# A change to a kernel

A Trainium2 kernel in raw Bass. Each change is traced through the code before it is run; then its result is given, and at the end why.

## The inputs

From the reference program:

~~~python
D_MODEL = 1024
BATCH = 1
SEQ = 512
DEPTH = 1
N_META = 16
EPS = 1e-6
POOL_WINDOWS = (2, 4, 8, 16)
N_POOL_GROUPS = 4
D_POOL = D_MODEL // 2
POOL_GROUP = D_POOL // N_POOL_GROUPS
N_HEADS = 8
D_LAT = D_MODEL // 8
N_IDX_HEADS = 8
D_IDX = 32
INDEX_SCALE = (N_IDX_HEADS ** -0.5) * (D_IDX ** -0.5)
ATTN_SCALE = D_LAT ** -0.5
Q_BLOCK = 128
TOP_K_MAX = 256
D_CONV = D_MODEL // 2
CONV_WIDTH = 3
N_BRANCH = 3
D_FF = -(-8 * D_MODEL // (3 * 256)) * 256
SPLITS = (D_POOL, N_HEADS * D_LAT, D_LAT, N_IDX_HEADS * D_IDX, D_IDX,
          N_IDX_HEADS, D_CONV, D_CONV, D_CONV, N_BRANCH * D_MODEL)
N_IN = sum(SPLITS)
PLE_DIM = 256
HEAD_DIM = 64
FOX_HEADS = 8
SB_HEADS = 8
FOX_WIDTH = FOX_HEADS * HEAD_DIM
SB_WIDTH = SB_HEADS * HEAD_DIM
D_FF_2 = 2816
FORGET_BIAS_INIT = 2.0
IN_SIZES = (FOX_WIDTH, FOX_WIDTH, FOX_WIDTH, FOX_HEADS, SB_WIDTH, SB_WIDTH, SB_WIDTH, D_MODEL, D_MODEL)
IN_WIDTH = 3 * FOX_WIDTH + FOX_HEADS + 3 * SB_WIDTH + 2 * D_MODEL
def setup_inputs(seed=0):
    out = dict(first_inputs(seed))
    for name, value in second_inputs(seed + 1).items():
        if name != "x":
            out[name + "_2"] = value
    return out
def setup_inputs(seed=0):
    import zlib
    import numpy as np
    out = dict(_drawn_inputs(seed))
    spreads = {}
    factors = {'b_gate': 8.0,
     'kv_norm_g': 3.856,
     'ffn1_norm_2': 2.801,
     'forget_bias_2': 45.992,
     'q_norm_2': 8.0,
     'k_norm_2': 8.0,
     'ffn2_norm_2': 3.363,
     'ple_norm_2': 54.576}
    for name, (base, spread) in spreads.items():
        noise = np.random.default_rng([zlib.crc32(name.encode()), seed]).standard_normal(out[name].shape)
        drawn = base * np.exp(spread * noise) if base else spread * noise
        out[name] = __import__('jax').numpy.asarray(drawn.astype(out[name].dtype))
    for name, factor in factors.items():
        out[name] = (out[name] * factor).astype(out[name].dtype)
    return out
~~~

## The kernel

This version passes the check below. Parts that the changes do not touch are left out, as marked.

~~~python
from contextlib import ExitStack
import concourse.bass as bass
from concourse import mybir
F32 = mybir.dt.float32
F32R = mybir.dt.float32r
ACT = mybir.ActivationFunctionType
ALU = mybir.AluOpType
AX = mybir.AxisListType
P = 128
D = 1024
DK = D // P
T = 512
META = 16
TM = T + META
HALF = TM // 2
ROW = 576
QB = T // P
CH = 2048
CW = CH // DK
EPS = 1e-6
HEADS = 8
D_LAT = 128
ATTN_SCALE = D_LAT ** -0.5
D_IDX = 32
INDEX_SCALE = HEADS ** -0.5 * D_IDX ** -0.5
TOP_K = T // 4
D_FF = 2816
FK = D_FF // P
HEAD_DIM = 64
DOWN_K = (8, 8, 6)
NEG = -1.0e30
UNITS = 4
TAKEN = -3.0e38
O_U, O_Q, O_C, O_QI, O_KI, O_CB, O_CC, O_CU, O_G = 0, 512, 1536, 1664, 1920, 1960, 2472, 2984, 3496
KW = D_IDX + HEADS
S_FQ, S_FK, S_FV, S_FL, S_SQ, S_SK, S_SV, S_GF, S_GS = 0, 512, 1024, 1536, 1544, 2056, 2568, 3080, 4104
C_LAT, C_QI, C_Q, C_U, C_CC, C_CU, C_CB, C_AC, C_GB, C_WB, C_O = 0, 1, 2, 6, 8, 10, 12, 14, 26, 30, 34
C_F = (38, 72, 135)
C_D = (60, 94, 157)
C_FQ, C_FK, C_FL, C_FV, C_SQ, C_SK, C_SV, C_GF, C_GS, C_MX, C_O2 = 106, 108, 110, 111, 113, 115, 117, 119, 123, 127, 131
C_PG, C_PP, N_CHUNKS = 169, 173, 174
V_N1, V_N2, V_FIN, V_F1, V_MX, V_F2, V_PL, V_BG, V_PS, V_CW, V_KV, V_QN, V_KN, V_ROWS, V_FP = (
    0, 8, 16, 24, 32, 40, 48, 56, 80, 84, 96, 97, 98, 99, 99)
STEPS, _n = [], 0
for _third in range(84):
    _k = 1 if _third < 40 or _third % 3 != 1 and _third < 82 else 0
    STEPS.append(range(_n, _n + _k))
    _n += _k
PAIRED = 2 * HEADS
SCORED = PAIRED * QB
DSA_STEPS = {6 + n * 54 // (QB * HEADS + QB - 1): n for n in range(QB * HEADS + QB)}
SCORES = [(q, h, k0, min(k0 + w, META + P * (q + 1)))
          for q in range(QB) for w in [META + P * (q + 1) if q < QB - 1 else HALF]
          for h in range(HEADS) for k0 in range(0, META + P * (q + 1), w)]
SCORE_LEAD = 4
# ... lines 56 to 61 stand in the diff
    return t[:, n, :] if isinstance(n, int) else t[:, bass.ds(n, 1), :].rearrange("p o t -> p (o t)")
def col(t, n):
    return t[:, n:n + 1] if isinstance(n, int) else t[:, bass.ds(n, 1)]
def build(nc, I, out):
    with ExitStack() as ctx:
        def sb(name, shape, dt=F32):
            return ctx.enter_context(nc.sbuf_tensor(name, shape, dt))
        def sem(name):
            return ctx.enter_context(nc.semaphore(name))
        hT = sb("hT", [P, DK, TM])
        vec = sb("vec", [P, V_ROWS + DK])
        xh = sb("xh", [P, DK, ROW], F32R)
        xl = sb("xl", [P, DK, ROW], F32R)
        eps = sb("eps", [P, 1])
        m8 = sb("m8", [P, 8])
        raw = sb("raw", [P, 2, CH])
        whi = sb("whi", [P, 2, CH], F32R)
        wlo = sb("wlo", [P, 2, CH], F32R)
        rs = sb("rs", [P, TM])
        rt = sb("rt", [P, TM])
        sq = sb("sq", [P, TM])
        ssum_start = (nc.sbuf_base + 31) // 32 * 32
        ssum = sb("ssum", [P, TM])
        ident = sb("ident", [P, P])
        identr = sb("identr", [P, P], F32R)
        ones = sb("ones", [P, P])
        causalr = sb("causalr", [P, P], F32R)
        strictr = sb("strictr", [P, P], F32R)
        first_start = (nc.sbuf_base + 31) // 32 * 32
        onesblk = sb("onesblk", [P, P])
        causal = sb("causal", [P, P])
        strict = sb("strict", [P, P])
        wi = sb("wi", [P, QB, HEADS])
        rest = sb("rest", [P, 3 * HEADS * QB])
        nmx = sb("nmx", [P, QB * HEADS])
        den = sb("den", [P, QB * HEADS])
        rden = sb("rden", [P, QB * HEADS])
        rtok = sb("rtok", [P, QB])
        fbias = sb("fbias", [8, 1])
        arena_cols = 27648
        lead = (128 - (nc.sbuf_base + 31) // 32 * 32) % 256 // 4
        if lead:
            sb("pad", [P, lead])
        start = (nc.sbuf_base + 31) // 32 * 32
        arena = sb("arena", [P, arena_cols])
        def at(name, off, shape, dt=F32):
            n = 1
            for s in shape[1:]:
                n *= s
            assert off + n <= arena_cols, name
            return nc.alloc_sbuf_tensor_at(name, shape, dt, offset=start + 4 * off)
# ... lines 113 to 116 left out
        cT = at("cT", 0, [P, TM])
        ctok = at("ctok", 528, [P, QB + 1, P])
# ... lines 119 to 122 left out
        al = at("al", 9472, [P, 4, T], F32R)
        coh = at("coh", 11520, [P, 4, T], F32R)
        col_ = at("col_", 13568, [P, 4, T], F32R)
        cl = at("cl", 15616, [P, TM])
        kw = at("kw", 16144, [KW, TM])
        qst = at("qst", 7424, [3 * D_IDX, HEADS, T], F32R)
        kst = at("kst", 11520, [3 * D_IDX, TM], F32R)
        qih = at("qih", 12048, [P, 2, T], F32R)
        qiT = at("qiT", 17200, [P, 2, T])
        rc = at("rc", 19280, [P, TM])
        u = at("u", 19808, [P, 4, TM])
        pooled = at("pooled", 15616, [P, 4, T])
        win = at("win", 17664, [P, 2, TM])
        cc = at("cc", 18720, [P, 4, TM])
        cv = [at("cv0", 20832, [P, TM])[:], at("cv1", 24432, [P, TM])[:]]
        cy = at("cy", 21360, [P, 4, T])
        pwt = at("pwt", 23408, [P, 4, P])
        co = at("co", 23920, [P, T])
        msum = at("msum", 15616, [P, DK, T])
        atl = at("atl", 7424, [P, HEADS, T], F32R)
        pT = at("pT", 11520, [P, QB + 1, T])
        lm = at("lm", 14080, [P, 2, TM])
        pr = at("pr", 23808, [P, 2, TM])
        gb = at("gb", 19712, [P, DK, T])
        mh = at("mh", 11520, [P, DK, T], F32R)
        ml = at("ml", 15616, [P, DK, T], F32R)
        qF = at("qF", 0, [P, 4, T])
        kF = at("kF", 2048, [P, 4, T])
        qS = at("qS", 4096, [P, 4, T])
        kS = at("kS", 6144, [P, 4, T])
        yfh = at("yfh", 0, [P, 4, T], F32R)
        yfl = at("yfl", 2048, [P, 4, T], F32R)
        ysh = at("ysh", 4096, [P, 4, T], F32R)
        ysl = at("ysl", 6144, [P, 4, T], F32R)
        vF = at("vF", 8192, [P, QB, HEADS, P], F32R)
        qt1 = [at(f"qt1{z}", 12288 + 2048 * z, [P, T], F32R) for z in range(2)]
        qt2 = [at(f"qt2{z}", 12800 + 2048 * z, [P, T], F32R) for z in range(2)]
        kt1 = [at(f"kt1{z}", 13312 + 2048 * z, [P, T], F32R) for z in range(2)]
        kt2 = [at(f"kt2{z}", 13824 + 2048 * z, [P, T], F32R) for z in range(2)]
        vS = [at("vS0", 12288, [P, QB, 4, P], F32R), at("vS1", 16384, [P, QB, 4, P], F32R)]
        qs = at("qs", 18432, [P, 4, T])
        fpTh = at("fpTh", 18432, [P, QB, T], F32R)
        fpTl = at("fpTl", 20480, [P, QB, T], F32R)
        rtq = at("rtq", 22528, [P, 4, T])
        pu = at("pu", 22528, [P, UNITS, T])
        sel = at("sel", 24576, [P, HEADS, P])
        rest_of = at("rest_of", 24576, [P, 2, T])
        fz = at("fz", 25600, [8, T])
        ft = at("ft", 26112, [8, T])
        fF = at("fF", 26624, [8, T])
        fFs = at("fFs", 27136, [8, T], F32R)
# ... lines 174 to 179 stand in the diff
        m2l = at("m2l", 20480, [P, DK, T], F32R)
        sg = at("sg", 0, [P, DK, T])
        pTh = at("pTh", 4096, [P, 2, T], F32R)
        pTl = at("pTl", 5120, [P, 2, T], F32R)
        ptT = at("ptT", 7168, [P, 2, T])
        ps = ctx.enter_context(nc.psum_tensor("ps", [P, 8, 512], F32))
        raw_in = [sem("raw_in0"), sem("raw_in1")]
        raw_taken = sem("raw_taken")
        w_hi = sem("w_hi")
        w_lo = sem("w_lo")
        hi_part, lo_part = sem("hi_part"), sem("lo_part")
        tile_done = sem("tile_done")
        acc_free = sem("acc_free")
        consts, ones_done = sem("consts"), sem("ones_done")
        x_in = [sem(f"x_in{n}") for n in range(DK)]
        lat_in, lat_hi, lat_lo = [sem("lat_in0"), sem("lat_in1")], sem("lat_hi"), sem("lat_lo")
        vec_in, misc_in = sem("vec_in"), sem("misc_in")
        hq_ln = sem("hq_ln")
        sq_done, ssum_done, xh_done, x_split = sem("sq_done"), sem("ssum_done"), sem("xh_done"), sem("x_split")
        ss_done, rt_done, rs_done = sem("ss_done"), sem("rt_done"), sem("rs_done")
        dve_seq = sem("dve_seq")
        act_seq = sem("act_seq")
# ... lines 202 to 207 stand in the diff
            sem("csq_done"), sem("css_done"), sem("crt_done"), sem("c_done"), sem("c_turned"), sem("ctok_done"))
        pooled_done, mix_done, ah_done, a_split = sem("pooled_done"), sem("mix_done"), sem("ah_done"), sem("a_split")
        co_done, coh_done, co_split = sem("co_done"), sem("coh_done"), sem("co_split")
        sig_done, mul_done, m_done, mh_done, m_split = (
            sem("sig_done"), sem("mul_done"), sem("m_done"), sem("mh_done"), sem("m_split"))
        silu_done, h_done, h_hi, h_split = sem("silu_done"), sem("h_done"), sem("h_hi"), sem("h_split")
        xn_done, gain_done = sem("xn_done"), sem("gain_done")
        sq2_done, ssum2_done, ms2_done, rt2_done = sem("sq2_done"), sem("ssum2_done"), sem("ms2_done"), sem("rt2_done")
        att = {k: {n: sem(f"{k}_{n}") for n in (
            "lg_ready", "mx_done", "lg_read", "exp_done", "p_ready", "pt_ready", "pt_copy_a", "pt_copy_d", "pv_ready", "hi_done",
            "y_split", "st_hi", "st_lo", "st_dup0", "st_dup1", "o_half", "y_sum")} for k in ("dsa", "fox", "sb")}
        hq_done, hq_ss, hq_rt, hq_out = sem("hq_done"), sem("hq_ss"), sem("hq_rt"), sem("hq_out")
        rtok_turned, rtok_done = sem("rtok_turned"), sem("rtok_done")
        fz_done, ft_done, f_done, f_hi, f_rows, f_lo = (
            sem("fz_done"), sem("ft_done"), sem("f_done"), sem("f_hi"), sem("f_rows"), sem("f_lo"))
        v_hi, st_zero = sem("v_hi"), sem("st_zero")
        p_in, ph_done, p_split = sem("p_in"), sem("ph_done"), sem("p_split")
        o_done, o_out = sem("o_done"), sem("o_out")
        def bank(c, t):
            return 2 * t if isinstance(c, int) and (C_GB <= c < C_WB or C_SQ <= c < C_MX) else 4 * (c % 2) + 2 * t
        def n_cols(c):
            if c == C_LAT:
                return DK * (P + KW)
            if c == C_FL:
                return DK * HEADS
            for d in C_D:
                if d <= c < d + 12 and (c - d) % 3 == 2:
                    return DOWN_K[2] * CW
            return CH
        def raw_level(c, per, i):
            return lin(32 * (c // 2 + c % 2), 16 * per, i)
        def score_bank(n):
            return 2 * (n % 4) + 1
        def turn_bank(n):
            return 5 - n % 2
        def out_bank(h):
            return 7 - h % 2
        def values_of(h):
            return vF[:, :, h, :] if h < HEADS else vS[(h - HEADS) // 4][:, :, h % 4, :]
        def outputs_of(i):
            return (yfh[:, i, :], yfl[:, i, :]) if i < 4 else (ysh[:, i - 4, :], ysl[:, i - 4, :])
        def near(h):
            return slice(HEAD_DIM * (h % 2), HEAD_DIM * (h % 2) + HEAD_DIM)
        def far(h):
            return slice(HEAD_DIM * (1 - h % 2), HEAD_DIM * (1 - h % 2) + HEAD_DIM)
        def part_rows(part):
            return (0, 3, 6, DK)[part], (0, 3, 6, DK)[part + 1]
        def stacked_at(n):
            return (n + 6) // QB if n % QB == 2 and n + 6 < SCORED else None
        kin = "(k p) n -> p k n"
        w1 = I["w_in"][0].rearrange(kin, p=P)
# ... lines 259 to 261 left out
        def _(sp):
            def slot(c, k, w):
                return raw[:, c % 2, 0:k * w].rearrange("p (k n) -> p k n", k=k)
            def load(c, parts, per=0, i=None):
# ... lines 266 to 268 left out
                for dst, src in parts:
                    sp.dma_start(dst, src).then_inc(raw_in[c % 2], 16)
# ... lines 271 to 392 left out
        def _(pool):
            pool.memset(ident[:], 0.0).then_inc(consts, 1)
# ... lines 395 to 399 left out
            pool.affine_select(out=ident[:], in_=ident[:], compare_op=ALU.not_equal, fill=1.0, base=0, **tri).then_inc(consts, 1)
# ... lines 401 to 405 left out
            def low(c, per=0, i=None):
                n = n_cols(c) // 4
                pool.wait_ge(w_hi, lin(c + 1, per, i))
                for part in range(4):
                    cs = slice(n * part, n * part + n)
                    ins = pool.tensor_tensor(wlo[:, c % 2, cs], raw[:, c % 2, cs], whi[:, c % 2, cs].bitcast(F32), ALU.subtract)
# ... lines 412 to 435 left out
            for z, first in enumerate((0, 32, 64, 96)):
                pool.wait_ge(consts, 12 + z)
                pool.affine_select(out=sel[:], in_=sel[:], compare_op=ALU.not_equal, fill=1.0, base=-first,
# ... lines 439 to 449 left out
            def low_of_part(c, part):
# ... lines 451 to 456 left out
                for z in range(2):
                    cs = slice(CW * k0 + half * z, CW * k0 + half * z + half)
                    ins = pool.tensor_tensor(wlo[:, c % 2, cs], raw[:, c % 2, cs], whi[:, c % 2, cs].bitcast(F32), ALU.subtract)
# ... lines 460 to 496 left out
        def _(pe):
            def passes(o, s, w_of, xhi, xlo, first, last):
                pe.matmul(o, w_of(whi), xhi, start=first, stop=False)
# ... lines 500 to 504 left out
            def chunk(c, hi, lo, per=0, i=None, X=None, full=(False, False), widths=(P, P), between=None, steps=None, ready=None):
# ... lines 506 to 510 left out
                for t in range(2):
# ... lines 512 to 516 left out
                    for k in range(DK):
# ... lines 518 to 524 left out
                        if full[t]:
                            for z in range(2):
                                cs = slice(HALF * z, HALF * z + HALF)
                                mm = passes(ps[0:m, b + z, 0:HALF], s, w_of, hi[:, k, cs], lo[:, k, cs], k == 0, k == DK - 1)
                        else:
                            cs = slice(0, T) if hi.shape[2] == T else slice(META, TM)
                            mm = passes(ps[0:m, b, :], s, w_of, hi[:, k, cs], lo[:, k, cs], k == 0, k == DK - 1)
                        if k == DK - 1:
                            mm.then_inc(tile_done, 1)
# ... lines 534 to 538 left out
            def norm_sums(S, c):
                pe.wait_ge(ssum_done, 9 * (S + 1))
                if S == 0:
                    for z in range(2):
                        mm = pe.matmul(ps[:, 5 + 2 * z, 0:HALF], ones[:], ssum[:, HALF * z:HALF * z + HALF], start=True, stop=True)
                else:
                    mm = pe.matmul(ps[:, bank(c + 1, 0) + 1, :], ones[:], ssum[:, META:TM], start=True, stop=True)
                if S == 2:
                    pe.wait_ge(ssum2_done, 9)
                    mm = pe.matmul(ps[:, bank(c + 1, 1) + 1, :], ones[:], ssum2, start=True, stop=True)
                mm.then_inc(ss_done, 1)
            def pair(c, hi_a, lo_a, hi_b, lo_b, per, i, second_ready=None):
                s = c % 2
                pe.wait_ge(w_lo, lin(c + 1, per, i))
                for t in range(2):
                    pe.wait_ge(acc_free, lin(2 * (c - 2) + t + 1, 2 * per, i))
                    for z, (h, l) in enumerate(((hi_a, lo_a), (hi_b, lo_b))):
                        if z and second_ready is not None:
                            pe.wait_ge(att["fox"]["y_split"], second_ready)
                        for k in range(4):
                            o = CW * (4 * z + k) + P * t
                            mm = passes(ps[:, bank(c, t) + z, :], s, lambda wt: wt[:, s, o:o + P],
                                        h[:, k, :], l[:, k, :], k == 0, k == 3)
                    mm.then_inc(tile_done, 1)
            def ffn(f, S, X):
# ... lines 564 to 567 left out
                    for j in range(2):
                        chunk(c + 2 + j, xh, xl, 2, i)
                c = C_D[f]
                with pe.Fori(0, 2) as i:
                    for j in range(2):
                        for r, kn in enumerate(DOWN_K):
                            cr, k0 = c + 3 * j + r, sum(DOWN_K[:r])
                            pe.wait_ge(w_lo, lin(cr + 1, 6, i))
                            if j == 0:
                                pe.wait_ge(h_split, FK * f + k0 + kn)
                            for t in range(2):
                                if r == 0:
                                    pe.wait_ge(acc_free, lin(2 * (c - 2 + j) + t + 1, 4 * j + 2 * t + 6, i))
                                for k in range(kn):
                                    o = CW * k + P * t
                                    mm = passes(ps[:, bank(c + j, t), :], cr % 2, lambda wt: wt[:, cr % 2, o:o + P],
                                                fh[:, k0 + k, :], fl[:, k0 + k, :], r == 0 and k == 0, r == 2 and k == kn - 1)
                                mm.then_inc(tile_done, 1)
            pe.wait_ge(consts, 9)
            chunk(C_LAT, xh, xl, X=0, full=(True, True), widths=(P, KW))
            chunk(C_QI, xh, xl, steps=lambda t, k: norm_sums(0, C_QI) if (t, k) == (0, 5) else None)
            def latent_sums():
                pe.wait_ge(csq_done, 1)
                for z in range(2):
                    mm = pe.matmul(ps[:, 5 + 2 * z, 0:HALF], ones[:], sq[:, HALF * z:HALF * z + HALF], start=True, stop=True)
                mm.then_inc(css_done, 1)
                for q in range(QB):
                    mm = pe.transpose(ps[:, 1, HEADS * q:HEADS * q + HEADS], kw[D_IDX:KW, META + P * q:META + P * q + P],
                                      ident[D_IDX:KW, D_IDX:KW])
                mm.then_inc(wi_turned, 1)
            chunk(C_Q, xh, xl, between=latent_sums)
            def score(n):
                q, h, k0, k1 = SCORES[n]
                if n >= 4:
                    pe.wait_ge(score_acc, n - 3)
                pe.matmul(ps[:, score_bank(n), 0:k1 - k0], qst[:, h, P * q:P * q + P], kst[:, k0:k1],
                          start=True, stop=True).then_inc(s_ready, 1)
            for j in range(3):
                def run(t, k):
                    n = DK * (2 * j + t) + k - SCORE_LEAD
                    if n == 0:
                        pe.wait_ge(qst_dup, 16)
                        pe.wait_ge(qst_lo, 4)
                        pe.wait_ge(ks_dup, 16)
                        pe.wait_ge(ks_lo, 1)
                        pe.wait_ge(wi_done, 1)
                        pe.wait_ge(crt_done, 1)
                    if 0 <= n < len(SCORES):
                        score(n)
                chunk(C_Q + 1 + j, xh, xl, steps=run)
            def turn_latents():
# ... lines 619 to 626 stand in the diff
            for c in range(C_U + 1, C_CB):
                chunk(c, xh, xl, full=(True, True))
            chunk(C_CB, xh, xl)
            def mix_pools():
                pe.wait_ge(misc_in, 32)
                pe.wait_ge(acc_free, 2 * C_CB)
                for g in range(4):
                    pe.wait_ge(pooled_done, g + 1)
                    pe.matmul(ps[:, 2 * g + 1, :], pwt[:, g, :], pooled[:, g, :], start=True, stop=True).then_inc(mix_done, 1)
            chunk(C_CB + 1, xh, xl, between=mix_pools)
            with pe.Fori(0, 2) as i:
                for q in range(2):
                    c = C_AC + 3 * q
                    chunk(c, xh, xl, 6, i)
                    chunk(c + 1, xh, xl, 6, i)
                    if q == 0:
                        pe.wait_ge(a_split, 4)
                        pe.wait_ge(co_split, 4)
                    pair(c + 2, ah, al, coh, col_, 6, i)
            def attention(A, read, scores, key_tiles, value_piece, bank_left, extra=0):
                def qk(n):
                    if n >= 2:
                        pe.wait_ge(A[read], n - 1)
                    scores(n).then_inc(A["lg_ready"], 1)
                def step(n):
                    if n + 2 < QB * HEADS:
                        qk(n + 2)
                    h, q = divmod(n, QB)
                    if 1 <= n <= QB * HEADS:
# ... lines 656 to 661 stand in the diff
                        value_piece(h - 1, q).then_inc(A["pv_ready"], 1)
                    if n < QB * HEADS:
                        pe.wait_ge(A["p_ready"], n + 1)
                        key_tiles(n, q).then_inc(A["pt_ready"], 1)
                return qk, step
            A = att["dsa"]
            def dsa_scores(n):
                h, q = divmod(n, QB)
                w = META + P * (q + 1)
                b = 1 + 2 * (n % 2)
                mm = pe.matmul(ps[:, b, 0:min(w, 512)], qT[:, h, P * q:P * q + P], cT[:, 0:min(w, 512)], start=True, stop=True)
                if w > 512:
                    mm = pe.matmul(ps[:, b + 1, 0:w - 512], qT[:, h, P * q:P * q + P], cT[:, 512:w], start=True, stop=True)
                return mm
# ... lines 676 to 688 stand in the diff
            qk, step = attention(A, "mx_done", dsa_scores, dsa_turn, dsa_piece, dsa_split, extra=1)
            pe.wait_ge(acc_free, 2 * (C_GB - 1))
            qk(0)
            qk(1)
            for j in range(4):
                def run(t, k):
                    n = DSA_STEPS.get(2 * DK * j + DK * t + k)
                    if n == 0:
                        pe.wait_ge(acc_free, 2 * C_GB)
                    if n is not None:
                        step(n)
                chunk(C_GB + j, xh, xl, steps=run)
            pe.wait_ge(acc_free, 2 * C_WB)
            with pe.Fori(0, 2) as i:
                for j in range(2):
                    chunk(C_WB + j, ath, atl, 2, i, ready=(att["dsa"]["y_split"], 0))
            with pe.Fori(0, 2) as i:
                for j in range(2):
                    chunk(C_O + j, mh, ml, 2, i, ready=(m_split, 0))
            ffn(0, 1, 1)
            ffn(1, 2, 2)
            chunk(C_FQ, xh, xl, X=3, between=lambda: norm_sums(3, C_FQ))
            def head_sums(n):
                pe.wait_ge(hq_done, n + 1)
                if n >= 2:
                    pe.wait_ge(hq_rt, n - 1)
                pe.matmul(ps[:, 5 + 2 * (n % 2), :], onesblk[:], rtq[:, n % 4, :], start=True, stop=True).then_inc(hq_ss, 1)
            chunk(C_FQ + 1, xh, xl)
            pe.wait_ge(rs_done, 4)
            for q in range(QB):
                mm = pe.transpose(ps[:, 1, P * q:P * q + P], rs[:, META + P * q:META + P * q + P], ident[:])
            mm.then_inc(rtok_turned, 1)
            head_sums(0)
            head_sums(1)
            for n, c in ((2, C_FK), (4, C_FK + 1)):
                chunk(c, xh, xl)
                head_sums(n)
                head_sums(n + 1)
            def tokens(c, steps=None):
                s = c % 2
                pe.wait_ge(w_lo, c + 1)
                for t in range(2):
                    pe.wait_ge(acc_free, 2 * (c - (1 if c >= C_SQ else 2)) + t + 1)
                    for z in range(2):
                        q = 2 * t + z
                        o = ps[:, bank(c, t), CW * z:CW * z + CW]
                        for k in range(DK):
                            th, tl = (x[:, k, META + P * q:META + P * q + P] for x in (xh, xl))
                            ch, clo = (wt[:, s, CW * k:CW * k + CW] for wt in (whi, wlo))
                            pe.matmul(o, th, ch, start=k == 0, stop=False)
                            pe.matmul(o, th, clo, start=False, stop=False)
                            mm = pe.matmul(o, tl, ch, start=False, stop=k == DK - 1)
                            if z and k == DK - 1:
                                mm.then_inc(tile_done, 1)
# ... lines 743 to 746 left out
            for k in range(DK):
                mm = passes(ps[0:HEADS, bank(C_FL, 0), :], 0, lambda wt: wt[:, C_FL % 2, HEADS * k:HEADS * k + HEADS],
                            xh[:, k, META:TM], xl[:, k, META:TM], k == 0, k == DK - 1)
            mm.then_inc(tile_done, 2)
# ... lines 751 to 783 left out
            def value_piece(h, j):
                o, v = ps[:, out_bank(h), P * j:T], values_of(h)
                if j == 0:
                    pe.wait_ge(F["pt_copy_a"], QB * (h + 1))
                    pe.wait_ge(F["pt_copy_d"], QB * (h + 1))
# ... lines 789 to 791 left out
                pe.matmul(o, v[:, j, :], fpTl[:, j, P * j:T], start=False, stop=j == QB - 1).then_inc(F["pv_ready"], 1)
            def second_step(n):
# ... lines 794 to 796 left out
                if n < SCORED:
                    if n >= 2:
                        pe.wait_ge(F["pt_copy_a"], n - 1)
                        pe.wait_ge(F["pt_copy_d"], n - 1)
                    pe.wait_ge(F["p_ready"], n + 1)
                    for j in range(q + 1):
                        mm = pe.transpose(ps[:, turn_bank(n), P * j:P * j + P], pu[:, n % UNITS, P * j:P * j + P], ident[:])
                    mm.then_inc(F["pt_ready"], 1)
# ... lines 805 to 836 left out
            for n in range(DK):
                if n >= 4:
                    pe.wait_ge(acc_free, 2 * C_PP + n - 3)
                for k in range(2):
                    o = D * k + P * n
                    mm = passes(ps[:, 2 * (n % 4) + 1, :], 0, lambda wt: wt[:, C_PP % 2, o:o + P],
                                pTh[:, k, :], pTl[:, k, :], k == 0, k == 1)
                mm.then_inc(tile_done, 1)
        @block.scalar
        def _(act):
# ... lines 847 to 872 left out
            def root(S):
                act.wait_ge(ss_done, S + 1)
                if S == 0:
                    act.activation(rt[:, 0:HALF], ps[:, 5, 0:HALF], ACT.Sqrt, bias=eps[:], scale=1.0 / D)
                    act.activation(rt[:, HALF:TM], ps[:, 7, 0:HALF], ACT.Sqrt, bias=eps[:], scale=1.0 / D).then_inc(rt_done, 1)
                else:
                    c = {1: C_F[0], 2: C_F[1], 3: C_FQ, 4: C_F[2], 5: C_PG}[S]
                    act.activation(rt[:, META:TM], ps[:, bank(c + 1, 0) + 1, :], ACT.Sqrt,
                                   bias=eps[:], scale=1.0 / D).then_inc(rt_done, 1)
            def ffn(f, S, gain):
# ... lines 883 to 890 left out
                if f == 1:
                    act.wait_ge(ms2_done, 1)
                    act.activation(rt[:, META:TM], ssum2, ACT.Sqrt, bias=eps[:], scale=1.0 / D).then_inc(rt2_done, 1)
# ... lines 894 to 926 left out
            for n in range(DK):
                if n >= 2:
                    act.wait_ge(ssum_done, n)
                act.activation((sq, rt)[n % 2][:], hT[:, n, :], ACT.Square).then_inc(sq_done, 1)
# ... lines 931 to 944 left out
            act.activation(rt[:, 0:HALF], ps[:, 5, 0:HALF], ACT.Sqrt, bias=eps[:], scale=1.0 / D_LAT)
            act.activation(rt[:, HALF:TM], ps[:, 7, 0:HALF], ACT.Sqrt, bias=eps[:], scale=1.0 / D_LAT).then_inc(crt_done, 1)
# ... lines 947 to 963 left out
            act.wait_ge(c_turned, 1)
            act.activation(ctok[:, 0:QB, :].rearrange("p q d -> p (q d)"), ps[:, 5, :], ACT.Copy).then_inc(ctok_done, 1)
            act.activation(ctok[0:META, QB, :], ps[0:META, 7, 0:P], ACT.Copy).then_inc(ctok_done, 1)
# ... lines 967 to 996 left out
            def probabilities(A, n, src, dst):
                act.wait_ge(A["mx_done"], n + 1)
                act.activation(dst, src, ACT.Exp, bias=nmx[:, n:n + 1], scale=-1.0,
                               accum_out=den[:, n:n + 1]).then_inc(A["exp_done"], 1)
            def copy_turned(A, n, bank_no, turned, heads_kept):
                h, q = divmod(n, QB)
                act.wait_ge(A["pt_ready"], n + 1)
                if heads_kept == 2 and h >= 2:
                    act.wait_ge(A["pv_ready"], QB * (h - 1))
                if heads_kept == 1 and h >= 1:
                    act.wait_ge(A["pv_ready"], n - QB + 1)
# ... lines 1008 to 1012 left out
            def dsa_unit(n):
                w = META + P * (n % QB + 1)
                if n >= 2:
                    act.wait_ge(A["pt_ready"], n - 1)
# ... lines 1017 to 1019 left out
            for slot in range(4 * 2 * DK):
                n = DSA_STEPS.get(slot)
                if n is not None:
                    if n % QB == QB - 1 and n >= QB:
                        h = n // QB - 1
                        act.wait_ge(A["pv_ready"], QB * (h + 1))
                        act.activation(ath[:, h, :], ps[:, 7, :], ACT.Copy).then_inc(A["hi_done"], 1)
                    if n < QB * HEADS:
                        copy_turned(A, n, 5, pT, 1)
# ... lines 1029 to 1113 left out
            def fox_unit(n):
                w = P * (n % QB + 1)
                if n >= UNITS:
                    act.wait_ge(F["pt_ready"], n - UNITS + 1)
                act.wait_ge(F["lg_ready"], n + 1)
                probabilities(F, n, ps[:, 2 * (n % 2) + 1, 0:w], pu[:, n % UNITS, 0:w])
            def stick_unit(n):
                w = P * (n % QB + 1)
                z = ps[:, 2 * (n % 2) + 1, 0:w]
                act.wait_ge(F["pt_ready"], n - UNITS + 1)
# ... lines 1124 to 1130 left out
            def second_step(n):
# ... lines 1132 to 1142 left out
                if q == QB - 1 and h >= 1:
                    act.wait_ge(F["pv_ready"], QB * h)
# ... lines 1145 to 1194 left out
        def _(dve):
            steps = [0]
            def link(ins):
                ins.then_inc(dve_seq, 1)
                steps[0] += 1
                dve.wait_ge(dve_seq, steps[0])
# ... lines 1201 to 1222 left out
            def root(S):
                lo = 0 if S == 0 else META
                dve.wait_ge(rt_done, S + 1)
                dve.reciprocal(rs[:, lo:TM], rt[:, lo:TM]).then_inc(rs_done, 1)
                dve.wait_ge(rs_done, S + 1)
            def closing_root():
                r = ssum[:, META:TM]
                dve.wait_ge(rt_done, 3)
                link(dve.reciprocal(r, rt[:, META:TM]))
                link(dve.tensor_tensor(ssum2, r, r, ALU.mult))
                dve.tensor_tensor(ssum2, ssum2, ps[:, bank(C_F[1] + 1, 1) + 1, :], ALU.mult).then_inc(ms2_done, 1)
                dve.wait_ge(rt2_done, 1)
                link(dve.reciprocal(rsx, rt[:, META:TM]))
# ... lines 1236 to 1301 left out
            dve.tensor_copy(identr[:], ident[:])
# ... lines 1303 to 1309 left out
            for n in range(DK):
                dve.wait_ge(sq_done, n + 1)
                dve.wait_ge(ssum_done, n + 1)
                dve.tensor_tensor(ssum[:], ssum[:], (sq, rt)[n % 2][:], ALU.add).then_inc(ssum_done, 1)
# ... lines 1314 to 1344 left out
            def search():
                for q in range(QB):
# ... lines 1347 to 1349 left out
                    link(stt(diag, causal[:], -TAKEN / -NEG, diag, ALU.mult, ALU.add))
                    for _ in range(TOP_K // 8):
                        link(dve.max(m8[:], s))
                        link(dve.match_replace(s, m8[:], s, TAKEN))
                        yield
                    link(dve.tensor_scalar(s, s, TAKEN, NEG, ALU.not_equal, ALU.mult))
                    link(dve.tensor_tensor(diag, diag, causal[:], ALU.add))
# ... lines 1357 to 1367 left out
            link(dve.reciprocal(rc[:], rt[:]))
            stt(cT[:], cl[:], vec[:, V_KV:V_KV + 1], rc[:], ALU.mult, ALU.mult).then_inc(c_done, 1)
            def pool_group(g):
# ... lines 1371 to 1373 left out
                for d in range(g + 1):
                    sh, lo = 1 << d, (2 << d) - 1
                    nxt = win[:, d % 2, :]
                    link(dve.tensor_tensor(nxt[:, lo:TM], cur[:, lo:TM], cur[:, lo - sh:TM - sh], ALU.add))
# ... lines 1378 to 1391 left out
            for j in range(2):
                for t in range(2):
                    scaled_full(cv[t], C_CU + j, t)
                for t in range(2):
                    g = 2 * j + t
                    dve.wait_ge(acc_free, 2 * (C_CU + j) + t + 1)
                    link(dve.tensor_tensor(cv[t], cv[t], cc[:, g, :], ALU.mult))
                    link(dve.tensor_scalar(cy[:, g, :], cv[t][:, META - 2:TM - 2], vec[:, V_CW + g:V_CW + g + 1], None, ALU.mult))
                    for r in (1, 2):
                        w = V_CW + 4 * r + g
                        link(stt(cy[:, g, :], cv[t][:, META - 2 + r:TM - 2 + r], vec[:, w:w + 1], cy[:, g, :], ALU.mult, ALU.add))
                some_search(5 - 3 * j)
            def gated_conv(c):
                for t in range(2):
                    g = 2 * (c - C_CB) + t
                    if g:
                        dve.wait_ge(co_split, g)
                    scaled(co[:], c, t)
                    dve.wait_ge(acc_free, 2 * c + t + 1)
                    dve.tensor_tensor(co[:], co[:], cy[:, g, :], ALU.mult).then_inc(co_done, 1)
                    dve.wait_ge(coh_done, g + 1)
                    dve.wait_ge(co_done, g + 1)
                    dve.tensor_tensor(col_[:, g, :], co[:], coh[:, g, :].bitcast(F32), ALU.subtract).then_inc(co_split, 1)
            gated_conv(C_CB)
            for g in range(4):
                dve.wait_ge(ah_done, g + 1)
                stt(al[:, g, :], ps[:, 2 * g + 1, :], vec[:, V_PS + g:V_PS + g + 1], ah[:, g, :].bitcast(F32),
                    ALU.mult, ALU.subtract).then_inc(a_split, 1)
            gated_conv(C_CB + 1)
            dve.wait_ge(co_split, 4)
            for i in range(2):
                for q in range(2):
                    c = C_AC + 3 * q
                    for kind in range(2):
                        for t in range(2):
                            scaled(tmp[:, 2 * kind + t, :], c + kind, t, 6, i)
                        some_search(4)
                    for t in range(2):
                        done(c + 2, t, 6, i)
                        b = bank(c + 2, t)
                        dve.wait_ge(sig_done, lin(4 * q + 2 + t + 1, 8, i))
                        dve.tensor_tensor(tmp[:, t, :], tmp[:, t, :], ps[:, b, :], ALU.mult).then_inc(mul_done, 1)
                        dve.tensor_tensor(tmp[:, 2 + t, :], tmp[:, 2 + t, :], ps[:, b + 1, :], ALU.mult).then_inc(acc_free, 1)
                        dve.wait_ge(mul_done, lin(2 * q + t + 1, 4, i))
                        dve.wait_ge(acc_free, lin(2 * (c + 2) + t + 1, 12, i))
                        dve.tensor_tensor(one(msum, lin(2 * q + t, 4, i)), tmp[:, t, :], tmp[:, 2 + t, :], ALU.add).then_inc(m_done, 1)
                    dve.wait_ge(m_done, lin(2 * q + 2, 4, i))
                    some_search(4)
            some_search(1000)
            def normalise(A, n, probs):
                dve.wait_ge(A["exp_done"], n + 1)
                link(dve.reciprocal(rden[:, n:n + 1], den[:, n:n + 1]))
                dve.tensor_scalar(probs, probs, rden[:, n:n + 1], None, ALU.mult).then_inc(A["p_ready"], 1)
            A = att["dsa"]
            def dsa_unit(n):
                w, b = META + P * (n % QB + 1), 1 + 2 * (n % 2)
                logits = ps[:, b:b + 2, :].rearrange("p b k -> p (b k)")[:, 0:w]
                dve.wait_ge(A["lg_ready"], n + 1)
                if n >= 2:
# ... lines 1451 to 1462 stand in the diff
            for slot in range(4 * 2 * DK):
                if slot % DK == DK - 1:
                    scaled(gb[:, slot // DK, :], C_GB + slot // (2 * DK), slot // DK % 2)
                n = DSA_STEPS.get(slot)
                if n is None:
                    continue
                if n + 2 < QB * HEADS:
                    dsa_unit(n + 2)
                if n % QB == QB - 1 and n >= QB:
                    h = n // QB - 1
# ... lines 1473 to 1480 stand in the diff
                nn = lin(n, per, i)
                dve.wait_ge(mh_done, lin(m0 + n + 1, per, i))
                dve.tensor_tensor(one(lo_part, nn), buf, one(hi_part, nn).bitcast(F32), ALU.subtract).then_inc(m_split, 1)
            with dve.Fori(0, 2) as i:
                for n in range(4):
                    c, t = C_WB + n // 2, n % 2
                    g = one(gb, lin(n, 4, i))
                    done(c, t, 2, i)
                    dve.wait_ge(sig_done, lin(16 + n + 1, 4, i))
                    dve.tensor_tensor(g, g, ps[:, bank(c, t), :], ALU.mult).then_inc(acc_free, 1)
                    dve.wait_ge(acc_free, lin(2 * c + t + 1, 4, i))
                    dve.tensor_tensor(g, g, one(msum, lin(n, 4, i)), ALU.add).then_inc(m_done, 1)
                    dve.wait_ge(m_done, lin(DK + n + 1, 4, i))
                    merged(ml, mh, g, n, 0, 4, i)
            project(C_O, 1, V_N2)
            ffn(0, 1, 1.0, V_FP)
            ffn(1, 2, 0.5, V_MX)
            root(3)
            def head_scaled(n, c):
                if n >= 4:
                    dve.wait_ge(hq_out, n - 3)
                scaled(qs[:, n % 4, :], c, n % 2)
            def head_normed(n):
                dst, g = (qF, V_QN) if n < 4 else (kF, V_KN)
                dve.wait_ge(hq_rt, n + 1)
                r = rtq[:, n % 4, :]
                if n < 4:
                    link(dve.tensor_scalar(r, r, -(HEAD_DIM ** -0.5), None, ALU.mult))
                stt(dst[:, n % 4, :], qs[:, n % 4, :], vec[:, g:g + 1], r, ALU.mult, ALU.mult).then_inc(hq_out, 1)
            for n0, c in ((0, C_FQ), (2, C_FQ + 1), (4, C_FK), (6, C_FK + 1)):
                if n0 == 2:
                    dve.wait_ge(rtok_turned, 1)
                    dve.tensor_copy(rtok[:], ps[:, 1, :].rearrange("p (q t) -> p q t", q=QB)[:, :, 0]).then_inc(rtok_done, 1)
                head_scaled(n0, c)
                head_scaled(n0 + 1, c)
                if n0:
                    head_normed(n0 - 2)
                    head_normed(n0 - 1)
            dve.wait_ge(tile_done, 2 * C_FL + 2)
            dve.wait_ge(misc_in, 32)
            dve.tensor_tensor(fz[:], ps[0:HEADS, bank(C_FL, 0), :], rsx[0:HEADS], ALU.mult).then_inc(acc_free, 2)
            dve.wait_ge(acc_free, 2 * C_FL + 2)
            dve.tensor_scalar(fz[:], fz[:], fbias[:, 0:1], None, ALU.add).then_inc(fz_done, 1)
            head_normed(6)
            head_normed(7)
            dve.wait_ge(ft_done, 1)
            dve.wait_ge(fz_done, 1)
            link(stt(fz[:], fz[:], 0.0, ft[:], ALU.min, ALU.subtract))
            dve.wait_ge(consts, 12)
            dve.tensor_tensor_scan(fF[:], fz[:], fz[:], 0.0, ALU.add, ALU.bypass).then_inc(f_done, 1)
            dve.wait_ge(f_done, 1)
# ... lines 1532 to 1553 left out
            def fox_low(n):
# ... lines 1555 to 1557 left out
                dve.tensor_tensor(lo, ps[:, turn_bank(n), 0:P * (q + 1)].rearrange("p (j t) -> p j t", j=q + 1), hi.bitcast(F32),
                                  ALU.subtract).then_inc(F["pt_copy_d"], 1)
# ... lines 1560 to 1564 left out
            def stick_share(n):
# ... lines 1566 to 1568 left out
                link(dve.tensor_tensor_scan(rest[:, ::-1], rest[:, ::-1], rest[:, ::-1], 1.0, ALU.mult, ALU.bypass))
# ... lines 1570 to 1663 left out
~~~

## The check

Each version is built for the chip and then run in the instruction-level simulator with its race detector on. The run must end, and the outputs must be finite and agree with the reference within bounds. A version can fail by a data race, a semaphore race, a deadlock, NaN or inf, wrong values, a read of memory that it has not written, or a refusal by the build. The simulator fills memory that was never written with NaN and refuses most reads of bytes that still belong to an earlier tile. The race detector takes semaphore waits and drains, with what follows from them, as order. Queue order serves between TensorE's matmuls and transposes, except in the row-tile case below; on another engine it does not order a compute instruction's write after an earlier compute instruction's read, whatever the distance. It also counts as data races, when nothing orders them, two engines on one PSUM bank and 32-partition quadrant, reads included; two matmuls from different row tiles of one tiling mode into one bank and quadrant; and two Pool instructions in which different Q7 cores both read or both write the same 16 partitions, the cores being counted from each operand's start partition. A wait on an engine's compute instruction covers its earlier compute instructions. Most reads of SBUF or PSUM bytes last written under another tensor's name are refused, padding included.

## Change 1, to the kernel above

~~~diff
--- before.py
+++ after.py
@@ -56,6 +56,8 @@
 def score_window(j, t):
     first = DK * (2 * j + t) - SCORE_LEAD
     return range(max(first, 0), min(first + DK, len(SCORES)))
+def seen_from(j):
+    return max(P * j - META, 0)
 def lin(value, per=0, i=None):
     return value if i is None else i * per + value
 def one(t, n):
@@ -174,6 +176,7 @@
         sq1 = [at(f"sq1{z}", 25600 + 1536 * z, [P, T], F32R) for z in range(2)]
         sk1 = [at("sk10", 26112, [P, T], F32R), nc.alloc_sbuf_tensor_at("sk11", [P, T], F32R, offset=first_start)]
         sk2 = [at("sk20", 26624, [P, T], F32R), nc.alloc_sbuf_tensor_at("sk21", [P, T], F32R, offset=ssum_start)]
+        edge = rt[0:META, 0:2 * META].rearrange("p (z m) -> p z m", z=2)
         ysum, yhalf = rt[:, 0:T], sq[:, 0:T]
         gates = at("gates", 8192, [P, 2 * DK, T])
         m2h = at("m2h", 16384, [P, DK, T], F32R)
@@ -202,6 +205,7 @@
         ks_hi, ks_lo, qi_hi, qst_hi, qst_lo, wi_turned, wi_done = (
             sem("ks_hi"), sem("ks_lo"), sem("qi_hi"), sem("qst_hi"), sem("qst_lo"), sem("wi_turned"), sem("wi_done"))
         sc_zero = sem("sc_zero")
+        edge_in = sem("edge_in")
         ks_dup, qst_dup = sem("ks_dup"), sem("qst_dup")
         s_ready, relu_done, score_acc = sem("s_ready"), sem("relu_done"), sem("score_acc")
         csq_done, css_done, crt_done, c_done, c_turned, ctok_done = (
@@ -619,8 +623,8 @@
                 pe.wait_ge(score_acc, len(SCORES))
                 pe.wait_ge(c_done, 1)
                 for q in range(QB):
-                    pe.transpose(ps[:, 5, P * q:P * q + P], cT[:, META + P * q:META + P * q + P], ident[:])
-                pe.transpose(ps[0:META, 7, 0:P], cT[:, 0:META], ident[:]).then_inc(c_turned, 1)
+                    pe.transpose(ps[:, 5, P * q:P * q + P], cT[:, P * q:P * q + P], ident[:])
+                pe.transpose(ps[0:META, 7, 0:P], cT[:, T:TM], ident[:]).then_inc(c_turned, 1)
             pe.wait_ge(score_acc, len(SCORES) - 2)
             chunk(C_U, xh, xl, full=(True, True), between=turn_latents)
             pe.wait_ge(ctok_done, 2)
@@ -656,6 +660,8 @@
                         pe.wait_ge(A["pt_copy_a"], n)
                         if extra:
                             pe.wait_ge(A["pt_copy_d"], n)
+                    if extra and n >= 2:
+                        pe.wait_ge(edge_in, min(n - 1, QB * HEADS))
                     if h >= 1:
                         if q == 0:
                             bank_left(h - 1)
@@ -676,13 +682,15 @@
             def dsa_turn(n, q):
                 src = pr[:, n % 2]
                 for j in range(q + 1):
-                    pe.transpose(ps[:, 5, P * j:P * j + P], src[:, META + P * j:META + P * j + P], ident[:])
-                return pe.transpose(ps[0:META, 6, 0:P], src[:, 0:META], ident[:])
+                    pe.transpose(ps[:, 5, P * j:P * j + P], src[:, P * j:P * j + P], ident[:])
+                return pe.transpose(ps[0:META, 6, 0:P], src[:, P * (q + 1):P * (q + 1) + META], ident[:])
             def dsa_piece(h, q):
                 o = ps[:, 7, :]
-                if q == 0:
-                    pe.matmul(o, ctok[0:META, QB, :], pT[0:META, QB, :], start=True, stop=False)
-                return pe.matmul(o[:, P * q:T], ctok[:, q, :], pT[:, q, P * q:T], start=False, stop=q == QB - 1)
+                first = seen_from(q)
+                mm = pe.matmul(o[:, first:T], ctok[:, q, :], pT[:, q, first:T], start=q == 0, stop=False)
+                if q == QB - 1:
+                    mm = pe.matmul(o[:, seen_from(QB):T], ctok[0:META, QB, :], pT[0:META, QB, seen_from(QB):T], start=False, stop=True)
+                return mm
             def dsa_split(h):
                 if h >= 1:
                     pe.wait_ge(A["y_split"], h)
@@ -1451,12 +1459,20 @@
                     dve.wait_ge(A["exp_done"], n - 1)
                 dve.tensor_tensor_reduce(lm[:, n % 2, 0:w], logits, sc[:, n % QB, 0:w], -1.0, 3.0e38, ALU.add, ALU.min,
                                          nmx[:, n:n + 1]).then_inc(A["mx_done"], 1)
-            def dsa_meta(n):
+            def dsa_edge(n):
+                dve.wait_ge(A["pt_ready"], n + 1)
+                if n >= 2:
+                    dve.wait_ge(edge_in, n - 1)
+                dve.tensor_copy(edge[:, n % 2, :], ps[0:META, 6, P - META:P]).then_inc(A["pt_copy_d"], 1)
+            def dsa_edge_in(n):
                 h, q = divmod(n, QB)
-                dve.wait_ge(A["pt_ready"], n + 1)
+                dve.wait_ge(A["pt_copy_d"], n + 1)
                 if h >= 1:
-                    dve.wait_ge(A["pv_ready"], n - QB + 1)
-                dve.tensor_copy(pT[0:META, QB, P * q:P * q + P], ps[0:META, 6, 0:P]).then_inc(A["pt_copy_d"], 1)
+                    dve.wait_ge(A["pv_ready"], min(n - QB + 2, QB * h))
+                c = seen_from(q + 1)
+                dve.tensor_copy(pT[0:META, q + 1, c:c + META], edge[:, n % 2, :]).then_inc(edge_in, 1)
+            for j in range(1, QB):
+                link(dve.memset(pT[:, j, seen_from(j):P * j], 0.0))
             for n in range(2):
                 dsa_unit(n)
                 normalise(A, n, pr[:, n % 2, 0:META + P * (n % QB + 1)])
@@ -1473,8 +1489,10 @@
                     dve.wait_ge(A["hi_done"], h + 1)
                     dve.tensor_tensor(atl[:, h, :], ps[:, 7, :], ath[:, h, :].bitcast(F32),
                                       ALU.subtract).then_inc(A["y_split"], 1)
+                if 1 <= n <= QB * HEADS:
+                    dsa_edge_in(n - 1)
                 if n < QB * HEADS:
-                    dsa_meta(n)
+                    dsa_edge(n)
                 if n + 2 < QB * HEADS:
                     normalise(A, n + 2, pr[:, n % 2, 0:META + P * ((n + 2) % QB + 1)])
             def merged(lo_part, hi_part, buf, n, m0, per, i):
~~~

### Trace

1. Hunks in order.
- `seen_from(j)`: values 0, 112, 240, 368, 496 for j = 0..4.
- `edge`: a view `rt[0:16, 0:32]` as two slots of 16 columns; new semaphore `edge_in`.
- `turn_latents`: `ctok` tiles 0..3 now hold `cT` columns 128q..128q+128, tile 4 holds columns 512..528. Banks 5 and 7.
- PE `step(n)`: new wait `edge_in >= min(n-1, 32)` for n >= 2.
- `dsa_turn`: key tiles aligned at 0; bank 6 takes columns 128(q+1)..+16 of `pr`.
- `dsa_piece`: bank 7, columns `first:T`, `start=q == 0`; tile 4 is added at q = 3.
- DVE: `dsa_meta` becomes `dsa_edge` (bank 6 to `edge`) and `dsa_edge_in` (`edge` to `pT`); three memsets of `pT`.
- DVE loop: `dsa_edge_in(n - 1)` comes before `dsa_edge(n)`.

2. Is the mathematics the same? Position p = 0..527 of `cT`; query i of 512 sees p <= 16 + i. Key tile j starts at 128j, so it is first seen by query 128j - 16 = `seen_from(j)`. For query tile q, w = 16 + 128(q+1); the edge read ends at exactly w, inside the written width of `pr`. Edge key m (0..15) is seen by local query >= 112 + m, so bank 6 columns 112:128 hold all nonzero terms, and `dsa_edge` copies `P - META:P`. It lands in `pT[0:16, q+1, c:c+16]`, with c = 112, 240, 368, 496. Rows 16..127 of those columns must be 0 for tiles 1..3: the memsets cover `pT[:, j, 112:128]`, `240:256`, `368:384`. Tile 4 is read only on `0:META`, columns 496:512, which the edge copy fills for q = 3. The body of `copy_turned` is left out; its source, bank 5 with q+1 tiles, keeps its shape. The sums agree.

3. PSUM flags. Piece q = 0 has `first = 0`, `start=True`, 128 partitions, all 512 columns of bank 7, so every bit is set before pieces 1..3 and the K = 16 matmul add. The old code also mixed a K = 16 matmul from partition 0 with K = 128 ones in this bank; the new one likewise starts at row 0, not another row tile. `pv_ready` sits on the last matmul, and the Trainium skill (TensorE: Matmul & The Clock Gate) states that matmuls end in program order. Sound.

4. Edge data before its reader. `step(n)` runs piece (h-1, q), h = n // 4. It reads the edge of unit 4(h-1) + q - 1 = n - 5; for q = 3 also unit n - 4. `edge_in >= n - 1` covers units 0..n-2. Steps run n = 0..35; at n = 35 the wait is 32, the full count from `dsa_edge_in(0..31)`. The memsets are linked on `dve_seq` before any `edge_in` increment, so the same wait covers them, and the link orders them before the first edge write.

5. Edge write after the previous head's read. `dsa_edge_in(n)` writes tile q+1. Its last reader is piece (h-1, q+1), increment number 4(h-1) + q + 2 = n - 2, for q < 3; for q = 3 it is piece (h-1, 3), number 4h. The wait `min(n - 2, 4h)` gives n = 4: 2; n = 6: 4; n = 7: min(5, 4) = 4; n = 31: min(29, 28) = 28. All match. ACT writes columns 128q.. of tiles j <= q, disjoint from the edge columns of tile q+1.

6. Deadlock? `dsa_edge_in(m)` is issued at DVE step m+1 and needs piece number m - 2, issued at PE step m+1 (q < 3) or m (q = 3). PE step m+1 needs `pt_copy_d >= m+1` (DVE step m) and `edge_in >= m` (`dsa_edge_in(m-1)`, DVE step m). Ahead of it in DVE step m+1, `dsa_unit(m+3)` needs `qk(m+3)`, the first thing in PE step m+1, and `y_split` needs `pv_ready` of the same PE step. No cycle forms.

7. Slots of `edge`. `dsa_edge(n)` waits `edge_in >= n - 1`, covering the read of slot n % 2 by `dsa_edge_in(n-2)`. `dsa_edge_in(n)` waits `pt_copy_d >= n + 1` for the write. Bank 6 is reused only after `pt_copy_d >= n`, as before. Is `rt` free? Its last readers are `root(0)` and the linked `dve.reciprocal(rc[:], rt[:])` after `crt_done`. The next ACT write is `root(1)` after `ss_done`, behind PE's wait on `edge_in >= 32`. `edge` is a view under the name `rt`, written before read. fp32 copies on 16 partitions from 0 are legal.

8. What lies under the memsets? `pT` is at 11520, 5 x 512 columns, 11520..14080. `coh` covers 11520..13568 and `col_` starts at 13568. The memsets hit 11520 + 512j + c: 12144..12160, 12784..12800, 13424..13440, that is `coh[:, 1..3]`. Readers of `coh`: DVE in `gated_conv`, closed by `dve.wait_ge(co_split, 4)`, and PE in `pair(c + 2, ah, al, coh, col_, 6, i)`. Has DVE seen the last `pair`? In its loop `done(c + 2, t, 6, i)` precedes the read of banks b, b+1 for each t; its body is left out, but the read of those banks passes the check, and `pair` gives only `tile_done`, attached to its last matmul `h[:, 3], l[:, 3]`. At i = 1, q = 1, t = 1 this is chunk 14 + 3 + 2 + 6 = 25, the last before C_GB = 26. All PE reads of `coh` end before the memsets, which follow `some_search(1000)`. `kst` (11520..12048) and `qih` (12048..13072) were already overwritten by `coh`. The write after read is ordered.

9. Names. Piece j reads `pT[:, j, seen_from(j):T]`: columns below 128j come from memset and edge under the name `pT`, the rest from ACT's copies for q >= j. Tile 4, columns 496:512 (14064..14080, once `col_`), is written as `pT` on 16 partitions and read on the same 16. `mh` reuses 11520 later: it follows the C_WB chunks, behind PE's last piece and its wait `edge_in >= 32`. A non-uint32 fp32 memset on DVE is legal.

10. PSUM neighbours. DVE reads bank 6 as before; C_GB chunks use banks 0 and 2; logits use 1..4. `turn_latents` keeps its banks, partitions and waits. The removed `dsa_meta` wait on `pv_ready` has moved to `dsa_edge_in`, and the bank 6 read keeps `pt_ready >= n + 1`. `edge_in` has a single producer in order, so its thresholds are unambiguous.

11. Weighing. No printed line gives a race, a cycle, a stale read or a wrong sum. The riskiest new access is the memset over `coh`, closed by the last `done(c + 2, t, 6, i)`; next is the edge write, closed by `min(n - QB + 2, QB * h)`. Columns 0..15 of the K = 16 matmul's position and the left-out ACT lines leave some doubt. The forecast is a pass.

Verdict before the run: it passes the check (chance of passing: 80 in 100).

### Result

The version passed the check. It also gave the right result on a Trainium2 chip.

## Why change 1 passed

A near version failed with a data race:

~~~text
PsumBankConflict: PSUM bank conflict (core 0): DVE READ(ps) and the earlier PE WRITE(ps) both use PSUM bank 6, partitions 0-31, and nothing orders them: the earlier instruction is PE instruction #1675 and engine DVE is only synchronized with PE instructions through #1672.
Prior Instruction I-3133 :  PE Matmult out=[dt.float32@ps_set+3200:[[4096, 16], [1, 128]]] in=[dt.float32@ident_set:[[128, 128], [1, 128]], dt.float32@pr_81_set+784:[[1056, 128], [1, 16]]] start_tensor_calc=True stop_tensor_calc=True is_transpose=True tile_size=(128, 32) tile_position=(0, 0)  update:S[dsa_pt_ready]++1
[cut]
~~~

From that version to this one (the hunks that bear on the fault; 2 others are left out):

~~~diff
--- before.py
+++ after.py
@@ -657,6 +659,8 @@
                     if 1 <= n <= QB * HEADS:
                         pe.wait_ge(A["pt_copy_a"], n)
+                        if extra:
+                            pe.wait_ge(A["pt_copy_d"], n)
                     if extra and n >= 2:
-                        pe.wait_ge(A["pt_copy_d"], min(n - 1, QB * HEADS))
+                        pe.wait_ge(edge_in, min(n - 1, QB * HEADS))
                     if h >= 1:
                         if q == 0:
@@ -680,6 +684,5 @@
                 for j in range(q + 1):
                     pe.transpose(ps[:, 5, P * j:P * j + P], src[:, P * j:P * j + P], ident[:])
-                o = P * (n % 2)
-                return pe.transpose(ps[0:META, 6, o:o + P], src[:, P * (q + 1):P * (q + 1) + META], ident[:])
+                return pe.transpose(ps[0:META, 6, 0:P], src[:, P * (q + 1):P * (q + 1) + META], ident[:])
             def dsa_piece(h, q):
                 o = ps[:, 7, :]
@@ -1458,11 +1461,15 @@
                                          nmx[:, n:n + 1]).then_inc(A["mx_done"], 1)
             def dsa_edge(n):
+                dve.wait_ge(A["pt_ready"], n + 1)
+                if n >= 2:
+                    dve.wait_ge(edge_in, n - 1)
+                dve.tensor_copy(edge[:, n % 2, :], ps[0:META, 6, P - META:P]).then_inc(A["pt_copy_d"], 1)
+            def dsa_edge_in(n):
                 h, q = divmod(n, QB)
-                dve.wait_ge(A["pt_ready"], n + 1)
+                dve.wait_ge(A["pt_copy_d"], n + 1)
                 if h >= 1:
                     dve.wait_ge(A["pv_ready"], min(n - QB + 2, QB * h))
-                c, o = seen_from(q + 1), P * (n % 2)
-                dve.tensor_copy(pT[0:META, q + 1, c:c + META],
-                                ps[0:META, 6, o + P - META:o + P]).then_inc(A["pt_copy_d"], 1)
+                c = seen_from(q + 1)
+                dve.tensor_copy(pT[0:META, q + 1, c:c + META], edge[:, n % 2, :]).then_inc(edge_in, 1)
             for j in range(1, QB):
                 link(dve.memset(pT[:, j, seen_from(j):P * j], 0.0))
@@ -1484,5 +1491,7 @@
                                       ALU.subtract).then_inc(A["y_split"], 1)
                 if 1 <= n <= QB * HEADS:
-                    dsa_edge(n - 1)
+                    dsa_edge_in(n - 1)
+                if n < QB * HEADS:
+                    dsa_edge(n)
                 if n + 2 < QB * HEADS:
                     normalise(A, n + 2, pr[:, n % 2, 0:META + P * ((n + 2) % QB + 1)])
~~~

The weak spot is PSUM bank 6, which PE's last transpose in `dsa_turn` writes and DVE reads. The deciding rule is in the Trainium skill (PSUM — Partial Sum Buffer): two engines must stay apart per bank and 32-partition quadrant, even on disjoint columns. The message agrees.

The near version alternated two 128-column ranges with `o = P * (n % 2)`, waited only for `pt_copy_d >= n - 1`, and read unit n - 1 one step late. In the message, `ps_set+3200` is 6 x 512 + 128, the second 128 columns of bank 6, which has 512. `pr_81_set+784` is 528 + 256, slot 1 with q = 1. The writer is likely unit 1's edge transpose and the reader likely `dsa_edge(0)` on the first 128. DVE had likely waited only for `qk(3)`: #1672, three instructions before #1675.

The passing version has `pe.wait_ge(A["pt_copy_d"], n)` ahead of unit n's transposes, and `dsa_edge(n)` waits for `pt_ready >= n + 1`, so the two engines alternate on the bank.

Staging through `edge` keeps that wait free of a cycle. The bank read needs no `pv_ready`; only `dsa_edge_in` waits on it. Without staging, unit 4's copy would need piece number 2, issued in PE step 5 behind `pt_copy_d >= 5` (not run).

The trace in hindsight. The forecast was right. Step 7 decided it with "Bank 6 is reused only after `pt_copy_d >= n`", and step 6 showed that this wait forms no cycle. Step 11 ranked the memset over `coh` riskiest and left out bank 6, where the near version failed.

Step 10 is false in "logits use 1..4". The base bank is 1 or 3, and w exceeds 512 only at q = 3 (odd n), so logits use banks 1, 3 and 4. Two smaller slips change nothing: in step 4 a piece with q = 0 reads tile 0, which has no edge, and in step 6 the piece needed at q = 3 is number m - 3 (4h, as step 5 has it), not m - 2.

Several steps rested on left-out lines: 2, 5 and 9 (`copy_turned`), 7 (ACT writes to `rt`) and 8 (`done`). The pass settles these for the check, along with the doubt over the K = 16 matmul; the chip run separately gave the right result.

To carry over. When a change moves or delays an engine's read of a PSUM bank that PE refills each step, check that a semaphore orders that read against the next PE write to the same bank and quadrant; alternating column halves is no separation. Then check that the reader's own waits do not depend on PE work issued behind that semaphore.
